# A change to a kernel

A Trainium2 kernel in Tile. Each change is traced through the code before it is run; then its result is given, and at the end why.

## The inputs

From the reference program:

~~~python
D_MODEL = 1024
BATCH = 1
SEQ = 512
DEPTH = 1
MIX_WIDTH = D_MODEL
ATTN_WIDTH = D_MODEL // 2
CONV_WIDTH = MIX_WIDTH - ATTN_WIDTH
HEAD_DIM = 64
N_HEADS = ATTN_WIDTH // HEAD_DIM
ROT_DIM = HEAD_DIM // 4
ROPE_THETA = 500000.0
MOBA_BLOCK = 256
MOBA_TOP_K = 3
Q_CHUNK = 64
CONV_WIDTH_K = 31
D_FF = 4 * D_MODEL
EPS = 1e-6
IN_COLS = 3 * ATTN_WIDTH + 2 * CONV_WIDTH
kernel_name = "hybrid_moba_conformer_parallel_heads"
_drawn_inputs = setup_inputs
def setup_inputs(seed: int = 0) -> dict:
    key = jax.random.key(seed)
    ks = jax.random.split(key, 16)
    f32 = jnp.float32
    L = DEPTH
    nrm = lambda k, shape, fan: jax.random.normal(k, shape, f32) * fan ** -0.5
    return {
        "x": jax.random.normal(ks[0], (BATCH, SEQ, D_MODEL), f32),
        "g_mix_norm": 1.0 + 0.02 * jax.random.normal(ks[1], (L, D_MODEL), f32),
        "w_in": nrm(ks[2], (L, D_MODEL, IN_COLS), D_MODEL),
        "b_glu": 0.02 * jax.random.normal(ks[3], (L, 2 * CONV_WIDTH), f32),
        "w_dw": nrm(ks[4], (L, CONV_WIDTH_K, 1, CONV_WIDTH), CONV_WIDTH_K),
        "b_dw": 0.02 * jax.random.normal(ks[5], (L, CONV_WIDTH), f32),
        "g_conv_ln": 1.0 + 0.02 * jax.random.normal(ks[6], (L, CONV_WIDTH), f32),
        "b_conv_ln": 0.02 * jax.random.normal(ks[7], (L, CONV_WIDTH), f32),
        "w_out": nrm(ks[8], (L, MIX_WIDTH, D_MODEL), MIX_WIDTH),
        "g_mlp_norm": 1.0 + 0.02 * jax.random.normal(ks[9], (L, D_MODEL), f32),
        "w_mlp_in": nrm(ks[10], (L, D_MODEL, D_FF), D_MODEL),
        "w_mlp_out": nrm(ks[11], (L, D_FF, D_MODEL), D_FF),
        "g_final": 1.0 + 0.02 * jax.random.normal(ks[12], (D_MODEL,), f32),
    }
def setup_inputs(seed=0):
    import zlib
    import numpy as np
    out = dict(_drawn_inputs(seed))
    spreads = {}
    factors = {'g_mix_norm': 5.251,
     'b_glu': 17.136,
     'b_dw': 13.095,
     'g_conv_ln': 58.118,
     'b_conv_ln': 22.66,
     'g_mlp_norm': 10.697,
     'g_final': 23.416}
    for name, (base, spread) in spreads.items():
        noise = np.random.default_rng([zlib.crc32(name.encode()), seed]).standard_normal(out[name].shape)
        drawn = base * np.exp(spread * noise) if base else spread * noise
        out[name] = __import__('jax').numpy.asarray(drawn.astype(out[name].dtype))
    for name, factor in factors.items():
        out[name] = (out[name] * factor).astype(out[name].dtype)
    return out
~~~

## The kernel

This version passes the check below.

~~~python
from collections import deque
from contextlib import ExitStack
import numpy as np
import concourse.bass as bass
import concourse.tile as tile
from concourse import mybir
from concourse._compat import with_exitstack
F32 = mybir.dt.float32
FR = mybir.dt.float32r
AF = mybir.ActivationFunctionType
OP = mybir.AluOpType
AX = mybir.AxisListType
P = 128
D = 1024
S = 512
NT = S // P
KD = D // P
AW = 512
CW = 512
NH = 8
HD = 64
HALF = 8
DFF = 4096
TAPS = 31
EPS = 1e-6
MASKED = -(2.0 ** 127)
POOL_BLOCKS = (0, 2)
CHUNK = 8
LAG = 3
PSTEP = 384
PCOLS = 1664
WARM = 24
C_BG = 0
C_BDW = 8
C_GLN = 12
C_BLN = 16
C_WDW = 20
C_COS = C_WDW + 4 * TAPS
C_SIN = C_COS + NT * HALF
C_G = C_SIN + NT * HALF
C_END = C_G + KD
@with_exitstack
def hybrid_layer(ctx: ExitStack, tc: tile.TileContext, x, pack, w_in, w_out, g_mlp, w1, w2, g_fin, out):
    nc = tc.nc
    perm = ctx.enter_context(tc.tile_pool(name="perm", bufs=1))
    psum = ctx.enter_context(tc.tile_pool(name="psum", bufs=8, space=bass.MemoryType.PSUM))
    ctx.enter_context(tc.manual_schedule())
    def acc(name):
        return psum.tile([P, 512], F32, tag="ps", name=name)
    def bank(name):
        return psum.tile([P, 512], F32, tag="ps", name=name)
    def f32(ap):
        return ap.bitcast(F32)
    def stat(name):
        return perm.tile([P, 1], F32, tag="st", name=name, bufs=32)
    def colblock(w, c):
        return w[:, c * P:(c + 1) * P].rearrange("(a p) b -> p a b", p=P)
    def rowpair(w, k, c0):
        return w[k * P:(k + 2) * P, c0:c0 + 512].rearrange("(a p) b -> p a b", p=P)
    srcs = []
    for i in range(4):
        srcs += [colblock(w_in, 16 + i), colblock(w_in, 12 + i)]
    for w in range(3):
        srcs += [rowpair(w_in, k, w * AW) for k in range(0, KD, 2)]
    for k0 in (0, 4):
        for hf in range(2):
            srcs += [rowpair(w_out, k, hf * 512) for k in (k0, k0 + 2)]
    for c in range(DFF // P // CHUNK):
        srcs += [colblock(w1, c * CHUNK + b) for b in range(CHUNK)]
        for hf in range(2):
            srcs += [rowpair(w2, c * CHUNK + k, hf * 512) for k in range(0, CHUNK, 2)]
    raws, parts = {}, {}
    RAW, SPL = 4, 3
    def load_unit():
        n = len(raws)
        if n < len(srcs):
            raw = perm.tile([P, 1024], F32, tag="raw", name=f"raw{n}", bufs=RAW)
            nc.sync.dma_start(raw.rearrange("p (a b) -> p a b", a=srcs[n].shape[1]), srcs[n])
            raws[n] = raw
    def split_unit(hi_eng=None):
        n = len(parts)
        if n < len(srcs):
            hi = perm.tile([P, 1024], FR, tag="wh", name=f"wh{n}", bufs=SPL)
            lo = perm.tile([P, 1024], FR, tag="wl", name=f"wl{n}", bufs=SPL)
            if hi_eng is nc.vector:
                nc.vector.tensor_copy(hi, raws[n])
            else:
                nc.scalar.copy(hi, raws[n])
            nc.vector.tensor_sub(lo, raws[n], f32(hi))
            a = srcs[n].shape[1]
            parts[n] = (hi.rearrange("p (a b) -> p a b", a=a), lo.rearrange("p (a b) -> p a b", a=a))
            load_unit()
    def resident_unit(hi, lo):
        n = len(parts)
        raw = raws[n].rearrange("p (a b) -> p a b", a=srcs[n].shape[1])
        nc.scalar.copy(hi, raw)
        nc.vector.tensor_sub(lo, raw, f32(hi))
        parts[n] = None
        nunit[0] += 1
        load_unit()
    nunit = [0]
    def unit(ahead=2):
        n = nunit[0]
        nunit[0] += 1
        while len(parts) < min(n + 1 + ahead, len(srcs)):
            split_unit()
        return parts[n]
    bgq = {"dve": deque(), "pool": deque()}
    credit = {"dve": 0.0, "pool": 0.0}
    share = {"dve": 0.6, "pool": 0.97}
    def background(us):
        for e, q in bgq.items():
            credit[e] += us * share[e]
            while q and credit[e] >= q[0][0]:
                cost, fn = q.popleft()
                credit[e] -= cost
                fn()
            if not q:
                credit[e] = min(credit[e], 0.0)
    def mm3(ps, sh, sl, mh, ml, first, last):
        nc.tensor.matmul(ps, sh, mh, start=first, stop=False)
        nc.tensor.matmul(ps, sh, ml, start=False, stop=False)
        nc.tensor.matmul(ps, sl, mh, start=False, stop=last)
        background(3 * mh.shape[-1] / 2400)
    xt = [perm.tile([P, D], F32, tag="x", name=f"x{t}", bufs=NT) for t in range(NT)]
    pk = perm.tile([P, C_END], F32, name="pk")
    for t in range(2):
        nc.sync.dma_start(xt[t], x[t * P:(t + 1) * P, :])
    nc.sync.dma_start(pk, pack)
    load_unit()
    load_unit()
    for t in range(2, NT):
        nc.sync.dma_start(xt[t], x[t * P:(t + 1) * P, :])
    load_unit()
    load_unit()
    mhalf = perm.tile([P, 1], F32, name="mhalf")
    nc.gpsimd.memset(mhalf, -0.5)
    ident = perm.tile([P, P], F32, name="ident")
    nc.gpsimd.memset(ident, 1.0)
    nc.gpsimd.affine_select(ident, ident, pattern=[[-1, P]], base=0, channel_multiplier=1,
                            compare_op=OP.is_equal, fill=0.0)
    warm = bank("warm")
    for _ in range(WARM):
        nc.tensor.transpose(warm[:, 0:P], ident, ident)
    identr = perm.tile([P, P], FR, name="identr")
    nc.vector.tensor_copy(identr, ident)
    maskf = perm.tile([P, P], F32, name="maskf")
    nc.gpsimd.memset(maskf, 0.0)
    nc.gpsimd.affine_select(maskf, maskf, pattern=[[-1, P]], base=0, channel_multiplier=1,
                            compare_op=OP.is_ge, fill=MASKED)
    maskr = perm.tile([P, P], FR, name="maskr")
    nc.vector.tensor_copy(maskr, maskf)
    def rsqrt_of(ssq, scale, add, name):
        ms = stat(f"ms_{name}")
        nc.gpsimd.tensor_scalar(ms, ssq, scale, add, op0=OP.mult, op1=OP.add)
        r = stat(f"r_{name}")
        nc.gpsimd.tensor_tensor(r, ms, mhalf, op=OP.pow)
        return r
    phA = ExitStack()
    pa = phA.enter_context(tc.tile_pool(name="pa", bufs=1))
    xh = perm.tile([P, KD, S], FR, tag="xh", name="xh")
    xl = perm.tile([P, KD, S], FR, tag="xl", name="xl")
    def norm1(t):
        xn = pa.tile([P, D], F32, tag="ptah", name=f"xn{t}", bufs=2)
        ssq = stat(f"ssq{t}")
        nc.scalar.activation(xn, xt[t], AF.Square, accum_out=ssq)
        r = rsqrt_of(ssq, 1.0 / D, EPS, f"n1{t}")
        nc.vector.tensor_scalar(xn, xt[t], r, None, op0=OP.mult)
        return xn
    KORD = (0, 2, 4, 6, 1, 3, 5, 7)
    def transpose_half(xns, hf):
        banks = [acc(f"tx{hf}{b}") for b in range(4)]
        for s in range(2):
            for c in KORD:
                nc.tensor.transpose(banks[c // 2][:, (c % 2) * 256 + s * P:(c % 2) * 256 + (s + 1) * P],
                                    xns[s][:, c * P:(c + 1) * P], ident)
        for c in KORD:
            tp = banks[c // 2][:, (c % 2) * 256:(c % 2 + 1) * 256]
            g = pk[:, C_G + c:C_G + c + 1]
            h, l = xh[:, c, hf * 256:(hf + 1) * 256], xl[:, c, hf * 256:(hf + 1) * 256]
            nc.scalar.activation(h, tp, AF.Copy, scale=g)
            nc.vector.scalar_tensor_tensor(l, tp, g, f32(h), op0=OP.mult, op1=OP.subtract)
    def block(ps, w, mh, ml, cols=slice(0, S)):
        for n, k in enumerate(KORD):
            mm3(ps[:, cols], w[0][:, k], w[1][:, k], mh[:, k, cols], ml[:, k, cols], n == 0, n == KD - 1)
    H0, H1 = slice(0, S // 2), slice(S // 2, S)
    xns = [norm1(0), norm1(1)]
    split_unit()
    transpose_half(xns, 0)
    split_unit()
    xns = [norm1(2), norm1(3)]
    hins, accs = {}, {}
    def wtap(i, j):
        c = C_WDW + i * TAPS + j
        return pk[:, c:c + 1]
    def conv_dve(i, j):
        if j == 0:
            nc.vector.tensor_scalar(accs[i], hins[i][:, 0:S], wtap(i, 0), pk[:, C_BDW + i:C_BDW + i + 1],
                                    op0=OP.mult, op1=OP.add)
        else:
            nc.vector.scalar_tensor_tensor(accs[i], hins[i][:, j:j + S], wtap(i, j), accs[i],
                                           op0=OP.mult, op1=OP.add)
    def conv_pool(i, j):
        if j == 0:
            nc.gpsimd.tensor_scalar(accs[i], hins[i][:, 0:S], wtap(i, 0), pk[:, C_BDW + i:C_BDW + i + 1],
                                    op0=OP.mult, op1=OP.add)
        else:
            tmp = pa.tile([P, S], F32, tag="ctmp", name=f"ct{i}_{j}", bufs=3)
            nc.scalar.activation(tmp, hins[i][:, j:j + S], AF.Copy, scale=wtap(i, j))
            nc.gpsimd.tensor_tensor(accs[i], accs[i], tmp, op=OP.add)
    def glu(i, zg, za):
        sg = pa.tile([P, S], F32, tag="sg", name=f"sg{i}", bufs=1)
        nc.scalar.activation(sg, zg, AF.Sigmoid, bias=pk[:, C_BG + 4 + i:C_BG + 5 + i])
        hin = pa.tile([P, TAPS - 1 + S], F32, tag="hin", name=f"hin{i}", bufs=4)
        nc.gpsimd.memset(hin[:, 0:TAPS - 1], 0.0)
        nc.vector.scalar_tensor_tensor(hin[:, TAPS - 1:], za, pk[:, C_BG + i:C_BG + i + 1], sg,
                                       op0=OP.add, op1=OP.mult)
        hins[i] = hin
        accs[i] = pa.tile([P, S], F32, tag="acc", name=f"acc{i}", bufs=4)
        e, fn, cost = ("pool", conv_pool, 1.33) if i in POOL_BLOCKS else ("dve", conv_dve, 0.67)
        for j in range(TAPS):
            bgq[e].append((cost, lambda i=i, j=j: fn(i, j)))
    z = [bank(f"u{n}") for n in range(3)]
    w = [unit(0), unit(1)]
    block(z[0], w[0], xh, xl, H0)
    block(z[1], w[1], xh, xl, H0)
    transpose_half(xns, 1)
    w.append(unit(0))
    block(z[2], w[2], xh, xl, H0)
    for n in range(3):
        block(z[n], w[n], xh, xl, H1)
        if n == 1:
            glu(0, z[0], z[1])
            split_unit()
    for n in range(3, 8):
        zn = bank(f"u{n}")
        block(zn, unit(), xh, xl)
        z.append(zn)
        if n % 2:
            glu(n // 2, z[n - 1], z[n])
    qTh = pa.tile([P, 4, S], FR, name="qTh")
    qTl = pa.tile([P, 4, S], FR, name="qTl")
    kTh = pa.tile([P, 4, S], FR, name="kTh")
    kTl = pa.tile([P, 4, S], FR, name="kTl")
    vh = pa.tile([P, NT, AW], FR, name="vh")
    vl = pa.tile([P, NT, AW], FR, name="vl")
    def kmajor(banks, mh, ml, k, w, kk, first, last):
        for t in range(NT):
            ts = slice(t * P, (t + 1) * P)
            mm3(banks[t], mh[:, k, ts], ml[:, k, ts], w[0][:, kk], w[1][:, kk], first, last)
    def rope(nm, t, ps):
        qf = pa.tile([P, AW], F32, tag="pr", name=f"{nm}f{t}", bufs=LAG + 1)
        nc.scalar.activation(qf, ps, AF.Copy, scale=HD ** -0.5 if nm == "q" else 1.0)
        qv = qf.rearrange("p (h d) -> p h d", h=NH)
        cos = pk[:, C_COS + t * HALF:C_COS + (t + 1) * HALF].unsqueeze(1).to_broadcast([P, NH, HALF])
        sin = pk[:, C_SIN + t * HALF:C_SIN + (t + 1) * HALF].unsqueeze(1).to_broadcast([P, NH, HALF])
        rt = pa.tile([P, 4, NH, HALF], F32, tag="rope", name=f"rp{nm}{t}", bufs=1)
        x1, x2 = qv[:, :, 0:HALF], qv[:, :, HALF:2 * HALF]
        nc.vector.tensor_tensor(rt[:, 0], x1, cos, op=OP.mult)
        nc.vector.tensor_tensor(rt[:, 1], x2, sin, op=OP.mult)
        nc.vector.tensor_tensor(rt[:, 2], x2, cos, op=OP.mult)
        nc.vector.tensor_tensor(rt[:, 3], x1, sin, op=OP.mult)
        nc.vector.tensor_tensor(x1, rt[:, 0], rt[:, 1], op=OP.subtract)
        nc.vector.tensor_tensor(x2, rt[:, 2], rt[:, 3], op=OP.add)
        return qf
    def rope_transpose(nm, t, qf):
        tp = bank(f"tp{nm}{t}")
        for p in range(4):
            nc.tensor.transpose(tp[:, p * P:(p + 1) * P], qf[:, p * P:(p + 1) * P], ident)
        h, l = (qTh, qTl) if nm == "q" else (kTh, kTl)
        tv = tp.rearrange("p (a b) -> p a b", a=4)
        hs, ls = h[:, :, t * P:(t + 1) * P], l[:, :, t * P:(t + 1) * P]
        nc.scalar.copy(hs, tv)
        nc.vector.tensor_sub(ls, tv, f32(hs))
    def project(nm, late):
        banks = [acc(f"{nm}{t}") for t in range(NT)]
        for kp in range(0, KD, 2):
            w = unit()
            for kk in range(2):
                kmajor(banks, xh, xl, kp + kk, w, kk, kp + kk == 0, kp + kk == KD - 1)
                if late:
                    late.popleft()()
        return banks
    def roped(nm, banks):
        qfs = [rope(nm, t, banks[t]) for t in range(NT)]
        return deque(lambda t=t: rope_transpose(nm, t, qfs[t]) for t in range(NT))
    share["dve"] = 0.7
    qb = project("q", deque())
    share["dve"] = 0.42
    kb = project("k", roped("q", qb))
    late = roped("k", kb)
    share["dve"] = 0.2
    vb = [acc(f"v{t}") for t in range(NT)]
    for kp in range(0, KD, 2):
        w = unit(1) if kp < 2 else None
        for kk in range(2):
            k = kp + kk
            if kp < 2:
                kmajor(vb, xh, xl, k, w, kk, k == 0, False)
                late.popleft()()
                late.popleft()()
    slots = [(h, qt) for h in range(NH) for qt in range(NT)]
    scored, probs, pT, tps = {}, {}, {}, {}
    def scores(h, qt):
        p, r0 = h // 2, (h % 2) * HD
        rows = slice(r0, r0 + HD)
        n = (qt + 1) * P
        qs = slice(qt * P, (qt + 1) * P)
        sp = bank(f"s{h}{qt}")
        qh, ql = qTh[rows, p, qs], qTl[rows, p, qs]
        kh, kl = kTh[rows, p, 0:n], kTl[rows, p, 0:n]
        nc.tensor.matmul(sp[:, 0:n], qh, kh, start=True, stop=False)
        nc.tensor.matmul(sp[:, 0:n], qh, kl, start=False, stop=False)
        nc.tensor.matmul(sp[:, 0:n], ql, kh, start=False, stop=False)
        nc.tensor.matmul(sp[:, qs], identr, maskr, start=False, stop=True)
        nm = stat(f"nm{h}{qt}")
        scored[h, qt] = sp, nm
    def row_max(h, qt):
        n = (qt + 1) * P
        sp, nm = scored[h, qt]
        nc.vector.tensor_reduce(nm, sp[:, 0:n], AX.X, OP.max, negate=True)
    def exponentials(h, qt):
        n = (qt + 1) * P
        sp, nm = scored.pop((h, qt))
        pr = pa.tile([P, S], F32, tag="pr", name=f"pr{h}{qt}", bufs=LAG + 1)
        sm = stat(f"sm{h}{qt}")
        nc.scalar.activation(pr[:, 0:n], sp[:, 0:n], AF.Exp, bias=nm, accum_out=sm)
        probs[h, qt] = pr, sm
    def normalise(h, qt):
        n = (qt + 1) * P
        pr, sm = probs[h, qt]
        rs = stat(f"rs{h}{qt}")
        nc.vector.reciprocal(rs, sm)
        nc.gpsimd.tensor_scalar(pr[:, 0:n], pr[:, 0:n], rs, 1.0, op0=OP.mult, op1=OP.mult)
    def prob_transpose(h, qt):
        pr, _ = probs.pop((h, qt))
        tp = bank(f"pt{h}{qt}")
        for j in range(qt + 1):
            nc.tensor.transpose(tp[:, j * P:(j + 1) * P], pr[:, j * P:(j + 1) * P], ident)
        tps[h, qt] = tp
    def key_tiles(pt, qt):
        back = 256 if qt == 3 else 0
        c0 = qt * P - back
        v = pt[:, c0:c0 + PSTEP * (qt + 1)].rearrange("p (a b) -> p a b", b=PSTEP)
        return v[:, :, back:back + P]
    def prob_high(h, qt):
        tp = tps[h, qt]
        if qt == 0:
            pT[h] = [pa.tile([P, PCOLS], FR, tag="ptah", name=f"ph{h}", bufs=2),
                     pa.tile([P, PCOLS], FR, tag="ptal", name=f"pl{h}", bufs=2)]
        nc.scalar.copy(key_tiles(pT[h][0], qt), tp[:, 0:(qt + 1) * P].rearrange("p (a b) -> p a b", b=P))
    def prob_low(h, qt):
        ph, pl = pT[h]
        tv = tps.pop((h, qt))[:, 0:(qt + 1) * P].rearrange("p (a b) -> p a b", b=P)
        nc.vector.tensor_sub(key_tiles(pl, qt), tv, f32(key_tiles(ph, qt)))
    mix, outs = {}, {}
    def values(h):
        p = h // 2
        ph, pl = pT.pop(h)
        op = bank(f"o{h}")
        outs[h] = op
        cs = slice(p * P, (p + 1) * P)
        for j in range(NT):
            q0 = j * P
            seen = slice(PSTEP * j + q0, PSTEP * j + S)
            mm3(op[:, q0:], vh[:, j, cs], vl[:, j, cs], ph[:, seen], pl[:, seen], j == 0, j == NT - 1)
    def mix_high(h):
        rows = slice((h % 2) * HD, (h % 2 + 1) * HD)
        nc.scalar.copy(mix["h"][rows, h // 2], outs[h][rows])
    def mix_low(h):
        p, rows = h // 2, slice((h % 2) * HD, (h % 2 + 1) * HD)
        op = outs.pop(h)
        nc.vector.tensor_sub(mix["l"][rows, p], op[rows], f32(mix["h"][rows, p]))
    ys = {}
    cps, cbs, lnr, yT = {}, {}, {}, {}
    def ln_transpose(t):
        cps[t] = acc(f"cp{t}")
        for i in range(4):
            nc.tensor.transpose(cps[t][:, i * P:(i + 1) * P], accs[i][:, t * P:(t + 1) * P], ident)
    def ln_stats(t):
        st = perm.tile([P, 6], F32, tag="bn", name=f"bn{t}", bufs=2)
        nc.vector.bn_stats(st, cps[t])
        mv = perm.tile([P, 2], F32, tag="mv", name=f"mv{t}", bufs=2)
        nc.vector.bn_aggr(mv, st)
        lnr[t] = mv, rsqrt_of(mv[:, 1:2], 1.0, EPS, f"ln{t}")
    def ln_scale(t):
        mv, r = lnr.pop(t)
        ys[t] = pa.tile([P, CW], F32, tag="hin", name=f"y{t}", bufs=4)
        nc.vector.tensor_scalar(ys[t], cps.pop(t), mv[:, 0:1], r, op0=OP.subtract, op1=OP.mult)
    def ln_back(i):
        cbs[i] = bank(f"cb{i}")
        for t in range(NT):
            nc.tensor.transpose(cbs[i][:, t * P:(t + 1) * P], ys[t][:, i * P:(i + 1) * P], ident)
    def ln_store(i):
        yT[i] = pa.tile([P, S], F32, tag="acc", name=f"yT{i}", bufs=4)
        nc.scalar.copy(yT[i], cbs.pop(i))
    def swish(i):
        nc.scalar.activation(yT[i], yT[i], AF.Silu, bias=pk[:, C_BLN + i:C_BLN + i + 1],
                             scale=pk[:, C_GLN + i:C_GLN + i + 1])
        nc.vector.tensor_copy(mix["h"][:, 4 + i], yT[i])
        nc.vector.tensor_sub(mix["l"][:, 4 + i], yT[i], f32(mix["h"][:, 4 + i]))
    events = []
    def at(place, fn, *args):
        events.append((place, len(events), fn, args))
    U = {}
    def take(n):
        U[n] = unit(0)
    def vmm(k, t):
        w, ts = U[17 + (k - 2) // 2], slice(t * P, (t + 1) * P)
        mm3(vb[t], xh[:, k, ts], xl[:, k, ts], w[0][:, k % 2], w[1][:, k % 2], False, k == KD - 1)
    def v_store(t):
        nc.scalar.copy(vh[:, t], vb[t])
        nc.vector.tensor_sub(vl[:, t], vb[t], f32(vh[:, t]))
    def mix_tiles():
        mix["h"] = perm.tile([P, KD, S], FR, tag="xh", name="mixh")
        mix["l"] = perm.tile([P, KD, S], FR, tag="xl", name="mixl")
    y0, y1 = {}, {}
    def omm(y, t, k, w, kk):
        if t not in y:
            y[t] = acc(f"y0{t}") if y is y0 else bank(f"y1{t}")
        ts = slice(t * P, (t + 1) * P)
        mm3(y[t], mix["h"][:, k, ts], mix["l"][:, k, ts], U[w][0][:, kk], U[w][1][:, kk], k == 0, False)
    def tap(e):
        if bgq[e]:
            bgq[e].popleft()[1]()
    NS = len(slots)
    for i, s in enumerate(slots):
        at(i, scores, *s)
        at(i + 0.2, row_max, *s)
        at(i + 0.6, exponentials, *s)
        at(i + 1.25, normalise, *s)
        at(i + LAG + 0.15, prob_transpose, *s)
        at(i + LAG + 0.4, prob_high, *s)
        at(i + LAG + 0.55, prob_low, *s)
    at(0, take, 17)
    at(0.7, split_unit)
    at(0.7, take, 18)
    at(3.2, split_unit)
    at(3.2, take, 19)
    for j in range(24):
        at(0.3 + j / 3, vmm, 2 + j // 4, j % 4)
    share["dve"] = share["pool"] = 0.0
    for i in range(10):
        at(i + 0.7, tap, "dve")
        at(i + 0.3, tap, "pool")
    at(7.9, mix_tiles)
    for t in range(NT):
        at(8.1 + 0.4 * t, v_store, t)
    for n, place in ((20, 5.7), (21, 18.7), (22, 22.7), (23, 30.6)):
        at(place, split_unit)
        at(place, take, n)
    for j in range(4):
        at(10.4 + 1.5 * j, ln_transpose, j)
        at(10.7 + 1.5 * j, ln_stats, j)
        at(11.5 + 1.5 * j, ln_scale, j)
        at(18.3 + j, ln_back, j)
        at(18.8 + j, ln_store, j)
    for h in range(NH):
        p = max(10.2, 4 * h + 8.3)
        at(p, values, h)
        at(p + 0.9, mix_high, h)
        at(p + 1.1, mix_low, h)
    for k in range(3):
        for j, d in enumerate((0.4, 1.7, 3.4)):
            at(8 * k + 14 + d, omm, y0, j, k, 20 + k // 2, k % 2)
    for k, place in enumerate((28.6, 29.4, 33.5)):
        at(place, omm, y0, 3, k, 20 + k // 2, k % 2)
    for t, place in enumerate((34.5, 35.5, 37, 38)):
        for k in range(3):
            at(place + 0.2 * k, omm, y1, t, k, 22 + k // 2, k % 2)
    for i in range(4):
        at(34.5 + i / 2, swish, i)
    for t in range(NT):
        at(39 + t / 4, omm, y0, t, 3, 21, 1)
        at(40 + t / 4, omm, y1, t, 3, 23, 1)
    events.sort(key=lambda e: e[:2])
    for _, _, fn, args in events:
        fn(*args)
    phA.close()
    pm = ctx.enter_context(tc.tile_pool(name="pm", bufs=1, reuse_waits="tile"))
    gml = perm.tile([P, D], F32, tag="gbc", name="gmlpbc", bufs=1)
    nc.scalar.dma_start(gml, bass.AP(tensor=g_mlp.tensor, offset=g_mlp.offset, ap=[[0, P], [1, D]]))
    c0 = {}
    def half_ssq(t, name):
        hn = pm.tile([P, D], F32, tag="ostage", name=f"{name}{t}", bufs=2)
        ssq = stat(f"ssq0{name}{t}")
        nc.scalar.activation(hn[:, 0:512], xt[t][:, 0:512], AF.Square, accum_out=ssq)
        c0[t] = stat(f"c0{name}{t}")
        nc.gpsimd.tensor_scalar(c0[t], ssq, 1.0 / D, EPS, op0=OP.mult, op1=OP.add)
    def norm(t, g, name, meanwhile=None, done=None):
        hn = pm.tile([P, D], F32, tag="ostage", name=f"{name}n{t}", bufs=2)
        ssq = stat(f"ssq1{name}{t}")
        nc.scalar.activation(hn[:, 512:], xt[t][:, 512:], AF.Square, accum_out=ssq)
        r = rsqrt_of(ssq, 1.0 / D, c0[t], f"{name}{t}")
        if meanwhile:
            meanwhile()
        for hf in range(2):
            cols = slice(hf * 512, (hf + 1) * 512)
            nc.vector.scalar_tensor_tensor(hn[:, cols], xt[t][:, cols], r, g[:, cols], op0=OP.mult, op1=OP.mult)
            if done:
                done(hn, t, cols)
        return hn
    ff = {}
    def ff_tiles(c):
        ff["h"] = pm.tile([P, CHUNK, S], FR, tag="ffh", name=f"ffh{c}")
        ff["l"] = pm.tile([P, CHUNK, S], FR, tag="ffl", name=f"ffl{c}")
    hTh = pm.tile([P, KD, S], FR, name="hTh")
    hTl = pm.tile([P, KD, S], FR, name="hTl")
    ff_tiles("w")
    for n in range(0, CHUNK, 2):
        resident_unit(ff["h"][:, n:n + 2], ff["l"][:, n:n + 2])
    def transpose_tile(t, src):
        tps = [acc(f"th{t}{b}") for b in range(2)]
        for c in range(KD):
            nc.tensor.transpose(tps[c // 4][:, (c % 4) * P:(c % 4 + 1) * P], src[:, c * P:(c + 1) * P], ident)
        return tps
    def store_tile(t, tps):
        for b, tp in enumerate(tps):
            h = hTh[:, 4 * b:4 * b + 4, t * P:(t + 1) * P]
            l = hTl[:, 4 * b:4 * b + 4, t * P:(t + 1) * P]
            tv = tp.rearrange("p (a b) -> p a b", a=4)
            nc.scalar.copy(h, tv)
            nc.vector.tensor_sub(l, tv, f32(h))
    hns = []
    for t in range(NT):
        for hf, ps in ((0, y0[t]), (1, y1[t])):
            cols = slice(hf * 512, (hf + 1) * 512)
            for k in range(4, KD):
                j = hf * 4 + k - 4
                ts = slice(t * P, (t + 1) * P)
                mm3(ps, mix["h"][:, k, ts], mix["l"][:, k, ts], ff["h"][:, j], ff["l"][:, j], False, k == KD - 1)
                if t and hf == 1 and k == 6:
                    th = transpose_tile(t - 1, hns[t - 1])
            if hf == 0 and t < 3:
                split_unit()
            nc.vector.tensor_add(xt[t][:, cols], xt[t][:, cols], ps)
            if hf == 0:
                half_ssq(t, "h")
        if t:
            hns.append(norm(t, gml, "h", lambda: store_tile(t - 1, th)))
        else:
            hns.append(norm(t, gml, "h"))
    NCH = DFF // P // CHUNK
    def relu_square(c, b, ps):
        rl = pm.tile([P, S], F32, tag="rl", name=f"rl{c}_{b}", bufs=2)
        nc.scalar.activation(rl, ps, AF.Relu)
        sq = pm.tile([P, S], F32, tag="sq", name=f"sq{c}_{b}", bufs=2)
        nc.vector.tensor_mul(sq, rl, rl)
        nc.scalar.copy(ff["h"][:, b], sq)
        nc.vector.tensor_sub(ff["l"][:, b], sq, f32(ff["h"][:, b]))
    def store(ot, t, cols):
        nc.sync.dma_start(out[t * P:(t + 1) * P, cols], ot[:, cols])
    gfi = None
    for c in range(NCH):
        ff_tiles(c)
        b0 = 0
        if c == 0:
            w = [unit(0) for n in range(3)]
            z = [bank(f"ff0_{n}") for n in range(3)]
            for n in range(3):
                block(z[n], w[n], hTh, hTl, H0)
                if n == 1:
                    store_tile(3, transpose_tile(3, hns[3]))
            for n in range(3):
                block(z[n], w[n], hTh, hTl, H1)
                relu_square(c, n, z[n])
                if n < 2:
                    split_unit()
            b0 = 3
            gfi = perm.tile([P, D], F32, tag="gbc", name="gfinbc", bufs=1)
            nc.scalar.dma_start(gfi, bass.AP(tensor=g_fin.tensor, offset=g_fin.offset, ap=[[0, P], [1, D]]))
        for b in range(b0, CHUNK):
            ps = bank(f"ff{c}_{b}")
            block(ps, unit(), hTh, hTl)
            relu_square(c, b, ps)
        def zmm(ps, k, t, w, first, last):
            ts = slice(t * P, (t + 1) * P)
            mm3(ps, ff["h"][:, k, ts], ff["l"][:, k, ts], w[0][:, k % 2], w[1][:, k % 2], first, last)
        for hf in range(2):
            cols = slice(hf * 512, (hf + 1) * 512)
            banks = [acc(f"z{c}{hf}{t}") for t in range(NT)]
            final = c == NCH - 1 and hf == 1
            tail = CHUNK - 4 if final else CHUNK
            for kp in range(0, tail, 2):
                w = unit()
                for k in (kp, kp + 1):
                    for t in range(NT):
                        zmm(banks[t], k, t, w, k == 0, k == CHUNK - 1)
            if not final:
                for t in range(NT):
                    nc.vector.tensor_add(xt[t][:, cols], xt[t][:, cols], banks[t])
                    if c == NCH - 1:
                        half_ssq(t, "f")
                continue
            w = [unit(0), unit(1)]
            for t in range(NT):
                for k in range(tail, CHUNK):
                    zmm(banks[t], k, t, w[(k - tail) // 2], False, k == CHUNK - 1)
                nc.vector.tensor_add(xt[t][:, cols], xt[t][:, cols], banks[t])
                norm(t, gfi, "f", done=store)
def _rope_tables():
    inv = np.float32(500000.0) ** (-np.arange(HALF, dtype=np.float32) * np.float32(2.0) / np.float32(2 * HALF))
    ang = np.arange(S, dtype=np.float32)[:, None] * inv.astype(np.float32)[None, :]
    return np.cos(ang).astype(np.float32), np.sin(ang).astype(np.float32)
def kernel(x, g_mix_norm, w_in, b_glu, w_dw, b_dw, g_conv_ln, b_conv_ln, w_out, g_mlp_norm, w_mlp_in,
           w_mlp_out, g_final):
    import concourse.bacc as bacc
    from concourse.bass_utils import run_bass_kernel_spmd
    def arr(a):
        return np.ascontiguousarray(np.asarray(a))
    pack = np.empty((P, C_END), np.float32)
    pack[:, C_BG:C_BG + 8] = arr(b_glu).reshape(8, P).T
    pack[:, C_BDW:C_BDW + 4] = arr(b_dw).reshape(4, P).T
    pack[:, C_GLN:C_GLN + 4] = arr(g_conv_ln).reshape(4, P).T
    pack[:, C_BLN:C_BLN + 4] = arr(b_conv_ln).reshape(4, P).T
    pack[:, C_WDW:C_COS] = arr(w_dw).reshape(TAPS, 4, P).transpose(2, 1, 0).reshape(P, 4 * TAPS)
    cos, sin = _rope_tables()
    pack[:, C_COS:C_SIN] = cos.reshape(NT, P, HALF).transpose(1, 0, 2).reshape(P, NT * HALF)
    pack[:, C_SIN:C_G] = sin.reshape(NT, P, HALF).transpose(1, 0, 2).reshape(P, NT * HALF)
    pack[:, C_G:C_END] = arr(g_mix_norm).reshape(KD, P).T
    arrays = {
        "x": arr(x).reshape(S, D),
        "pack": pack,
        "w_in": arr(w_in).reshape(D, -1),
        "w_out": arr(w_out).reshape(D, D),
        "g_mlp": arr(g_mlp_norm).reshape(1, D),
        "w1": arr(w_mlp_in).reshape(D, DFF),
        "w2": arr(w_mlp_out).reshape(DFF, D),
        "g_fin": arr(g_final).reshape(1, D),
    }
    nc = bacc.Bacc("TRN2", target_bir_lowering=False, num_devices=1)
    args = [nc.dram_tensor(n, a.shape, F32, kind="ExternalInput").ap() for n, a in arrays.items()]
    args.append(nc.dram_tensor("out", (S, D), F32, kind="ExternalOutput").ap())
    with tile.TileContext(nc) as tc:
        hybrid_layer(tc, *args)
    r = run_bass_kernel_spmd(nc, [arrays], core_ids=[0])
    return r.results[0]["out"].reshape(1, S, D)
~~~

## The check

Each version is built for the chip and then run in the instruction-level simulator with its race detector on. The run must end, and the outputs must be finite and agree with the reference within bounds. A version can fail by a data race, a semaphore race, a deadlock, NaN or inf, wrong values, a read of memory that it has not written, or a refusal by the build. The simulator fills memory that was never written with NaN and refuses most reads of bytes that still belong to an earlier tile. Tile gives a tile its slot at its first write; tiles of one tag take their slots in the order in which the code first writes them, while other ready work may be reordered; a deadlock over slots is found when the kernel is built. The race detector takes semaphore waits and drains, with what follows from them, as order. Queue order serves between TensorE's matmuls and transposes, except in the row-tile case below; on another engine it does not order a compute instruction's write after an earlier compute instruction's read, whatever the distance. It also counts as data races, when nothing orders them, two engines on one PSUM bank and 32-partition quadrant, reads included; two matmuls from different row tiles of one tiling mode into one bank and quadrant; and two Pool instructions in which different Q7 cores both read or both write the same 16 partitions, the cores being counted from each operand's start partition. A wait on an engine's compute instruction covers its earlier compute instructions. Most reads of SBUF or PSUM bytes last written under another tensor's name are refused, padding included.

## Change 1, to the kernel above

~~~diff
--- before.py
+++ after.py
@@ -29,7 +29,7 @@
 LAG = 3
 PSTEP = 384
 PCOLS = 1664
-WARM = 24
+WARM = 14
 C_BG = 0
 C_BDW = 8
 C_GLN = 12
@@ -71,22 +71,24 @@
             srcs += [rowpair(w2, c * CHUNK + k, hf * 512) for k in range(0, CHUNK, 2)]
     raws, parts = {}, {}
     RAW, SPL = 4, 3
-    def load_unit():
+    def load_unit(pieces=1):
         n = len(raws)
         if n < len(srcs):
             raw = perm.tile([P, 1024], F32, tag="raw", name=f"raw{n}", bufs=RAW)
-            nc.sync.dma_start(raw.rearrange("p (a b) -> p a b", a=srcs[n].shape[1]), srcs[n])
+            a = srcs[n].shape[1]
+            for i in range(pieces):
+                r = slice(i * a // pieces, (i + 1) * a // pieces)
+                nc.sync.dma_start(raw.rearrange("p (a b) -> p a b", a=a)[:, r], srcs[n][:, r])
             raws[n] = raw
-    def split_unit(hi_eng=None):
+    def split_unit(pieces=1):
         n = len(parts)
         if n < len(srcs):
             hi = perm.tile([P, 1024], FR, tag="wh", name=f"wh{n}", bufs=SPL)
             lo = perm.tile([P, 1024], FR, tag="wl", name=f"wl{n}", bufs=SPL)
-            if hi_eng is nc.vector:
-                nc.vector.tensor_copy(hi, raws[n])
-            else:
-                nc.scalar.copy(hi, raws[n])
-            nc.vector.tensor_sub(lo, raws[n], f32(hi))
+            for i in range(pieces):
+                c = slice(i * 1024 // pieces, (i + 1) * 1024 // pieces)
+                nc.scalar.copy(hi[:, c], raws[n][:, c])
+                nc.vector.tensor_sub(lo[:, c], raws[n][:, c], f32(hi[:, c]))
             a = srcs[n].shape[1]
             parts[n] = (hi.rearrange("p (a b) -> p a b", a=a), lo.rearrange("p (a b) -> p a b", a=a))
             load_unit()
@@ -124,14 +126,16 @@
         background(3 * mh.shape[-1] / 2400)
     xt = [perm.tile([P, D], F32, tag="x", name=f"x{t}", bufs=NT) for t in range(NT)]
     pk = perm.tile([P, C_END], F32, name="pk")
-    for t in range(2):
+    def load_x(t):
         nc.sync.dma_start(xt[t], x[t * P:(t + 1) * P, :])
+    load_x(0)
     nc.sync.dma_start(pk, pack)
+    load_x(1)
+    load_unit(2)
     load_unit()
     load_unit()
-    for t in range(2, NT):
-        nc.sync.dma_start(xt[t], x[t * P:(t + 1) * P, :])
-    load_unit()
+    load_x(2)
+    load_x(3)
     load_unit()
     mhalf = perm.tile([P, 1], F32, name="mhalf")
     nc.gpsimd.memset(mhalf, -0.5)
@@ -160,35 +164,48 @@
     pa = phA.enter_context(tc.tile_pool(name="pa", bufs=1))
     xh = perm.tile([P, KD, S], FR, tag="xh", name="xh")
     xl = perm.tile([P, KD, S], FR, tag="xl", name="xl")
-    def norm1(t):
-        xn = pa.tile([P, D], F32, tag="ptah", name=f"xn{t}", bufs=2)
-        ssq = stat(f"ssq{t}")
-        nc.scalar.activation(xn, xt[t], AF.Square, accum_out=ssq)
-        r = rsqrt_of(ssq, 1.0 / D, EPS, f"n1{t}")
-        nc.vector.tensor_scalar(xn, xt[t], r, None, op0=OP.mult)
-        return xn
-    KORD = (0, 2, 4, 6, 1, 3, 5, 7)
-    def transpose_half(xns, hf):
+    def transpose_half(hf):
         banks = [acc(f"tx{hf}{b}") for b in range(4)]
         for s in range(2):
-            for c in KORD:
-                nc.tensor.transpose(banks[c // 2][:, (c % 2) * 256 + s * P:(c % 2) * 256 + (s + 1) * P],
-                                    xns[s][:, c * P:(c + 1) * P], ident)
-        for c in KORD:
-            tp = banks[c // 2][:, (c % 2) * 256:(c % 2 + 1) * 256]
+            for c in range(KD):
+                nc.tensor.transpose(banks[c % 4][:, c // 4 * 256 + s * P:c // 4 * 256 + (s + 1) * P],
+                                    xt[2 * hf + s][:, c * P:(c + 1) * P], ident)
+        return banks
+    def store_half(hf, banks):
+        for c in range(KD):
+            tp = banks[c % 4][:, c // 4 * 256:(c // 4 + 1) * 256]
             g = pk[:, C_G + c:C_G + c + 1]
             h, l = xh[:, c, hf * 256:(hf + 1) * 256], xl[:, c, hf * 256:(hf + 1) * 256]
             nc.scalar.activation(h, tp, AF.Copy, scale=g)
             nc.vector.scalar_tensor_tensor(l, tp, g, f32(h), op0=OP.mult, op1=OP.subtract)
+    rs, rq = [], []
+    def norm1(t):
+        junk = pa.tile([P, D], F32, tag="ptah", name=f"junk{t}", bufs=2)
+        ssq = stat(f"ssq{t}")
+        nc.scalar.activation(junk, xt[t], AF.Square, accum_out=ssq)
+        r = perm.tile([P, 1], F32, tag="r1", name=f"r1{t}", bufs=NT)
+        ms = stat(f"ms_n1{t}")
+        nc.gpsimd.tensor_scalar(ms, ssq, 1.0 / D, EPS, op0=OP.mult, op1=OP.add)
+        nc.gpsimd.tensor_tensor(r, ms, mhalf, op=OP.pow)
+        q = perm.tile([P, 1], F32, tag="rq", name=f"rq{t}", bufs=NT)
+        nc.gpsimd.tensor_scalar(q, r, HD ** -0.5, 1.0, op0=OP.mult, op1=OP.mult)
+        rs.append(r)
+        rq.append(q)
+    def scales_on_rows():
+        rb = acc("rb")
+        for t in range(NT):
+            nc.tensor.matmul(rb[:, t * P:(t + 1) * P], rs[t].to_broadcast([P, P]), ident, start=True, stop=True)
+        rbc = pa.tile([P, S], F32, tag="osum", name="rbc", bufs=1)
+        nc.scalar.copy(rbc, rb)
+        return rbc
     def block(ps, w, mh, ml, cols=slice(0, S)):
-        for n, k in enumerate(KORD):
-            mm3(ps[:, cols], w[0][:, k], w[1][:, k], mh[:, k, cols], ml[:, k, cols], n == 0, n == KD - 1)
+        for k in range(KD):
+            mm3(ps[:, cols], w[0][:, k], w[1][:, k], mh[:, k, cols], ml[:, k, cols], k == 0, k == KD - 1)
     H0, H1 = slice(0, S // 2), slice(S // 2, S)
-    xns = [norm1(0), norm1(1)]
+    tx = transpose_half(0)
+    split_unit(2)
+    store_half(0, tx)
     split_unit()
-    transpose_half(xns, 0)
-    split_unit()
-    xns = [norm1(2), norm1(3)]
     hins, accs = {}, {}
     def wtap(i, j):
         c = C_WDW + i * TAPS + j
@@ -210,10 +227,12 @@
             nc.gpsimd.tensor_tensor(accs[i], accs[i], tmp, op=OP.add)
     def glu(i, zg, za):
         sg = pa.tile([P, S], F32, tag="sg", name=f"sg{i}", bufs=1)
-        nc.scalar.activation(sg, zg, AF.Sigmoid, bias=pk[:, C_BG + 4 + i:C_BG + 5 + i])
+        nc.vector.tensor_mul(sg, zg, rbc)
+        nc.scalar.activation(sg, sg, AF.Sigmoid, bias=pk[:, C_BG + 4 + i:C_BG + 5 + i])
         hin = pa.tile([P, TAPS - 1 + S], F32, tag="hin", name=f"hin{i}", bufs=4)
         nc.gpsimd.memset(hin[:, 0:TAPS - 1], 0.0)
-        nc.vector.scalar_tensor_tensor(hin[:, TAPS - 1:], za, pk[:, C_BG + i:C_BG + i + 1], sg,
+        nc.vector.tensor_mul(hin[:, TAPS - 1:], za, rbc)
+        nc.vector.scalar_tensor_tensor(hin[:, TAPS - 1:], hin[:, TAPS - 1:], pk[:, C_BG + i:C_BG + i + 1], sg,
                                        op0=OP.add, op1=OP.mult)
         hins[i] = hin
         accs[i] = pa.tile([P, S], F32, tag="acc", name=f"acc{i}", bufs=4)
@@ -221,15 +240,20 @@
         for j in range(TAPS):
             bgq[e].append((cost, lambda i=i, j=j: fn(i, j)))
     z = [bank(f"u{n}") for n in range(3)]
-    w = [unit(0), unit(1)]
+    w = [unit(0), unit(0)]
     block(z[0], w[0], xh, xl, H0)
     block(z[1], w[1], xh, xl, H0)
-    transpose_half(xns, 1)
+    tx = transpose_half(1)
+    split_unit()
+    store_half(1, tx)
     w.append(unit(0))
     block(z[2], w[2], xh, xl, H0)
+    for t in range(NT):
+        norm1(t)
     for n in range(3):
         block(z[n], w[n], xh, xl, H1)
         if n == 1:
+            rbc = scales_on_rows()
             glu(0, z[0], z[1])
             split_unit()
     for n in range(3, 8):
@@ -242,15 +266,14 @@
     qTl = pa.tile([P, 4, S], FR, name="qTl")
     kTh = pa.tile([P, 4, S], FR, name="kTh")
     kTl = pa.tile([P, 4, S], FR, name="kTl")
-    vh = pa.tile([P, NT, AW], FR, name="vh")
-    vl = pa.tile([P, NT, AW], FR, name="vl")
+    vhl = pa.tile([P, NT, NH, 2, HD], FR, name="vhl")
     def kmajor(banks, mh, ml, k, w, kk, first, last):
         for t in range(NT):
             ts = slice(t * P, (t + 1) * P)
             mm3(banks[t], mh[:, k, ts], ml[:, k, ts], w[0][:, kk], w[1][:, kk], first, last)
     def rope(nm, t, ps):
         qf = pa.tile([P, AW], F32, tag="pr", name=f"{nm}f{t}", bufs=LAG + 1)
-        nc.scalar.activation(qf, ps, AF.Copy, scale=HD ** -0.5 if nm == "q" else 1.0)
+        nc.scalar.activation(qf, ps, AF.Copy, scale=rq[t] if nm == "q" else rs[t])
         qv = qf.rearrange("p (h d) -> p h d", h=NH)
         cos = pk[:, C_COS + t * HALF:C_COS + (t + 1) * HALF].unsqueeze(1).to_broadcast([P, NH, HALF])
         sin = pk[:, C_SIN + t * HALF:C_SIN + (t + 1) * HALF].unsqueeze(1).to_broadcast([P, NH, HALF])
@@ -355,22 +378,26 @@
         nc.vector.tensor_sub(key_tiles(pl, qt), tv, f32(key_tiles(ph, qt)))
     mix, outs = {}, {}
     def values(h):
-        p = h // 2
         ph, pl = pT.pop(h)
         op = bank(f"o{h}")
         outs[h] = op
-        cs = slice(p * P, (p + 1) * P)
         for j in range(NT):
-            q0 = j * P
-            seen = slice(PSTEP * j + q0, PSTEP * j + S)
-            mm3(op[:, q0:], vh[:, j, cs], vl[:, j, cs], ph[:, seen], pl[:, seen], j == 0, j == NT - 1)
-    def mix_high(h):
+            seen = slice(PSTEP * j + j * P, PSTEP * j + S)
+            v = vhl[:, j, h].rearrange("p a d -> p (a d)")
+            nc.tensor.matmul(op[:, j * P:], v, ph[:, seen], start=j == 0, stop=False)
+            nc.tensor.matmul(op[:, j * P:], v, pl[:, seen], start=False, stop=j == NT - 1)
+    def mix_sum(h):
         rows = slice((h % 2) * HD, (h % 2 + 1) * HD)
-        nc.scalar.copy(mix["h"][rows, h // 2], outs[h][rows])
-    def mix_low(h):
-        p, rows = h // 2, slice((h % 2) * HD, (h % 2 + 1) * HD)
         op = outs.pop(h)
-        nc.vector.tensor_sub(mix["l"][rows, p], op[rows], f32(mix["h"][rows, p]))
+        low = pa.tile([HD, S], F32, tag="sg", name=f"ol{h}", bufs=1)
+        nc.scalar.copy(low, op[HD:])
+        if h % 2 == 0:
+            outs["sum"] = pa.tile([P, S], F32, tag="osum", name=f"os{h}", bufs=1)
+        nc.vector.tensor_add(outs["sum"][rows], op[0:HD], low)
+    def mix_split(h):
+        hi, lo = mix["h"][:, h // 2], mix["l"][:, h // 2]
+        nc.scalar.copy(hi, outs["sum"])
+        nc.vector.tensor_sub(lo, outs["sum"], f32(hi))
     ys = {}
     cps, cbs, lnr, yT = {}, {}, {}, {}
     def ln_transpose(t):
@@ -409,8 +436,9 @@
         w, ts = U[17 + (k - 2) // 2], slice(t * P, (t + 1) * P)
         mm3(vb[t], xh[:, k, ts], xl[:, k, ts], w[0][:, k % 2], w[1][:, k % 2], False, k == KD - 1)
     def v_store(t):
-        nc.scalar.copy(vh[:, t], vb[t])
-        nc.vector.tensor_sub(vl[:, t], vb[t], f32(vh[:, t]))
+        v = vb[t].rearrange("p (h d) -> p h d", h=NH)
+        nc.scalar.activation(vhl[:, t, :, 0], v, AF.Copy, scale=rs[t])
+        nc.vector.scalar_tensor_tensor(vhl[:, t, :, 1], v, rs[t], f32(vhl[:, t, :, 0]), op0=OP.mult, op1=OP.subtract)
     def mix_tiles():
         mix["h"] = perm.tile([P, KD, S], FR, tag="xh", name="mixh")
         mix["l"] = perm.tile([P, KD, S], FR, tag="xl", name="mixl")
@@ -458,8 +486,9 @@
     for h in range(NH):
         p = max(10.2, 4 * h + 8.3)
         at(p, values, h)
-        at(p + 0.9, mix_high, h)
-        at(p + 1.1, mix_low, h)
+        at(p + 0.9, mix_sum, h)
+        if h % 2:
+            at(p + 1.3, mix_split, h)
     for k in range(3):
         for j, d in enumerate((0.4, 1.7, 3.4)):
             at(8 * k + 14 + d, omm, y0, j, k, 20 + k // 2, k % 2)
@@ -482,24 +511,18 @@
     nc.scalar.dma_start(gml, bass.AP(tensor=g_mlp.tensor, offset=g_mlp.offset, ap=[[0, P], [1, D]]))
     c0 = {}
     def half_ssq(t, name):
-        hn = pm.tile([P, D], F32, tag="ostage", name=f"{name}{t}", bufs=2)
+        sq = pm.tile([P, S], F32, tag="rl", name=f"{name}{t}", bufs=2)
         ssq = stat(f"ssq0{name}{t}")
-        nc.scalar.activation(hn[:, 0:512], xt[t][:, 0:512], AF.Square, accum_out=ssq)
+        nc.scalar.activation(sq, xt[t][:, 0:512], AF.Square, accum_out=ssq)
         c0[t] = stat(f"c0{name}{t}")
         nc.gpsimd.tensor_scalar(c0[t], ssq, 1.0 / D, EPS, op0=OP.mult, op1=OP.add)
-    def norm(t, g, name, meanwhile=None, done=None):
+    def norm_stats(t, name):
         hn = pm.tile([P, D], F32, tag="ostage", name=f"{name}n{t}", bufs=2)
         ssq = stat(f"ssq1{name}{t}")
         nc.scalar.activation(hn[:, 512:], xt[t][:, 512:], AF.Square, accum_out=ssq)
-        r = rsqrt_of(ssq, 1.0 / D, c0[t], f"{name}{t}")
-        if meanwhile:
-            meanwhile()
-        for hf in range(2):
-            cols = slice(hf * 512, (hf + 1) * 512)
-            nc.vector.scalar_tensor_tensor(hn[:, cols], xt[t][:, cols], r, g[:, cols], op0=OP.mult, op1=OP.mult)
-            if done:
-                done(hn, t, cols)
-        return hn
+        return hn, rsqrt_of(ssq, 1.0 / D, c0[t], f"{name}{t}")
+    def norm_scale(hn, t, r, g, cols):
+        nc.vector.scalar_tensor_tensor(hn[:, cols], xt[t][:, cols], r, g[:, cols], op0=OP.mult, op1=OP.mult)
     ff = {}
     def ff_tiles(c):
         ff["h"] = pm.tile([P, CHUNK, S], FR, tag="ffh", name=f"ffh{c}")
@@ -536,10 +559,12 @@
             nc.vector.tensor_add(xt[t][:, cols], xt[t][:, cols], ps)
             if hf == 0:
                 half_ssq(t, "h")
+        hn, r = norm_stats(t, "h")
         if t:
-            hns.append(norm(t, gml, "h", lambda: store_tile(t - 1, th)))
-        else:
-            hns.append(norm(t, gml, "h"))
+            store_tile(t - 1, th)
+        for hf in range(2):
+            norm_scale(hn, t, r, gml, slice(hf * 512, (hf + 1) * 512))
+        hns.append(hn)
     NCH = DFF // P // CHUNK
     def relu_square(c, b, ps):
         rl = pm.tile([P, S], F32, tag="rl", name=f"rl{c}_{b}", bufs=2)
@@ -548,8 +573,16 @@
         nc.vector.tensor_mul(sq, rl, rl)
         nc.scalar.copy(ff["h"][:, b], sq)
         nc.vector.tensor_sub(ff["l"][:, b], sq, f32(ff["h"][:, b]))
-    def store(ot, t, cols):
-        nc.sync.dma_start(out[t * P:(t + 1) * P, cols], ot[:, cols])
+    def final_norm(t, before):
+        ot, r = norm_stats(t, "f")
+        if before:
+            before()
+        def finish():
+            for hf in range(2):
+                cols = slice(hf * 512, (hf + 1) * 512)
+                norm_scale(ot, t, r, gfi, cols)
+                nc.sync.dma_start(out[t * P:(t + 1) * P, cols], ot[:, cols])
+        return finish
     gfi = None
     for c in range(NCH):
         ff_tiles(c)
@@ -593,11 +626,13 @@
                         half_ssq(t, "f")
                 continue
             w = [unit(0), unit(1)]
+            finish = None
             for t in range(NT):
                 for k in range(tail, CHUNK):
                     zmm(banks[t], k, t, w[(k - tail) // 2], False, k == CHUNK - 1)
                 nc.vector.tensor_add(xt[t][:, cols], xt[t][:, cols], banks[t])
-                norm(t, gfi, "f", done=store)
+                finish = final_norm(t, finish)
+            finish()
 def _rope_tables():
     inv = np.float32(500000.0) ** (-np.arange(HALF, dtype=np.float32) * np.float32(2.0) / np.float32(2 * HALF))
     ang = np.arange(S, dtype=np.float32)[:, None] * inv.astype(np.float32)[None, :]
~~~

### Trace

1. Hunks in order.
- `WARM` goes from 24 to 14.
- `load_unit(pieces)` and `split_unit(pieces)` cut DMAs and splits (tags raw, wh, wl), and `hi_eng` goes.
- The x, pack and unit loads are reordered.
- `transpose_half` reads raw `xt` and maps banks by `c % 4`. `store_half` is separate. `norm1` fills tags r1 and rq. `scales_on_rows` adds bank `rb` and tile `rbc` (tag osum). `KORD` goes.
- `glu` multiplies by `rbc`, `rope` scales by `rq`/`rs`, and `vhl` replaces `vh`, `vl`.
- `values`, `mix_sum` and `mix_split` replace the three-product form, and `v_store` scales by `rs[t]`.
- `half_ssq` moves to tag rl. `norm` splits into `norm_stats` and `norm_scale`. `final_norm` defers its finish by one tile.

2. Pieces. A column unit has a = 8, so `pieces=2` gives r = 0:4 and 4:8, which is columns 0:512 and 512:1024. The split slices are the same two. With `pieces=1` the slice is the whole tile. Units 0 to 3 fill the four raw slots, and unit 4 is loaded only after the first split has read raw0. No byte is left out.

3. wh/wl slots (3). Splits 0 and 1 come before the blocks, and `unit(0)` twice asks for 1 then 2 parts. Split 2 sits between the halves and `unit(0)` returns part 2. Split 3 after `n == 1` needs wh0, whose last reader, `block(z[0], ..., H1)`, is already emitted. Does the PE wait on a later instruction there? Its H1 work for n = 2 needs only part 2. No cycle.

4. Transposes. c = 0: bank 0, columns 0:256. c = 3: bank 3, 0:256. c = 4: bank 0, 256:512. c = 7: bank 3, 256:512. s = 0, 1 fill the two 128-column parts. `store_half` reads the same ranges. Source tiles are `xt[0..1]`, then `xt[2..3]`, both loaded. ACT on c+1 and DVE on c fall in different banks, and same-bank pairs are serialised by Tile.

5. PSUM slots. First writes run warm, tx0 x4, u0, u1, tx1 x4, u2, rb, u3. At rb only u0, u1 and u2 must be live, since the tx1 banks are released by `store_half`, emitted earlier. rb is released by one copy. Eight slots suffice.

6. Is deferring the norm right algebraically? `xh` now carries x·g, so each projection lacks r of its token. In `rb`, lhsT[k,m] = r[k] and rhs is the identity, so out[m,n] = r[n]. Four matmuls fill columns 0:128 to 384:512, each with `start=True`. Each clears the bank's bits but not its data, as the Trainium skill's PSUM page states, and none accumulates later. For u blocks tokens lie on columns, so `rbc` fits. For q, k, v tokens lie on partitions, so `rs[t]` fits, and `rq` carries r/8. All four projection kinds are scaled exactly once.

7. Who writes `rs` before use? `norm1(0..3)` is emitted before the H1 blocks, `scales_on_rows` after the first two of them. `normalise` assigns its own local `rs`, so the outer list survives. `rbc` is assigned in the enclosing function before the first `glu` call. The junk tiles have no reader; tag ptah's two slots turn over on the write alone.

8. `glu` operands: `tensor_mul(sg, zg, rbc)` has one PSUM input. The second product writes hin[30:542], then runs in place at equal addresses. Sigmoid in place waits on the DVE write through Tile. The new matmuls call no `background`, and the calls that `values` no longer makes ran with both shares at 0.0, so conv taps still finish as before.

9. `vhl` is [128, 4, 8, 2, 64]. `v_store` writes plane 0 and plane 1 for all 8 heads from a [P, 8, 64] PSUM view. In `values`, `vhl[:, j, h]` is 128 contiguous columns, 64 high and 64 low. j = 0 covers 512 columns with start, j = 2 covers 256:512, j = 3 covers 384:512 and stops. Rows 0:64 hold vh·(ph+pl) and rows 64:128 hold vl·(ph+pl), and their sum is the head output. The formerly omitted low·low term only helps accuracy.

10. `mix_sum`: ACT reads PSUM partitions 64:128 into `low` at 0:64, a 64-partition start on a quadrant boundary. DVE adds op[0:64] (PSUM) to `low` (SBUF) and writes rows 0:64 or 64:128. Only one input is SBUF, so the skill's two-quadrant hang does not apply. DVE waits on `low`, hence on the ACT read of the bank.

11. Are sums complete before the split and `omm`? h = 0 sums at 11.1, h = 1 at 13.2, split at 13.6, omm k = 0 at 14.4. h = 3: split 21.6, omm 22.4. h = 5: split 29.6, omm 30.4; t = 3 at 33.5. h = 7: split 37.6, omm 39. osum is rewritten at 17.2, after 13.6, and `rbc` was last read in `glu(3)`. For the `low` tiles the single-slot sg tag turns over DVE read to ACT write, emitted in order.

12. Space. perm in bytes: x 16384, pk 864, raw 16384, wh+wl 24576, ident/mask 2048, mhalf 32, xh+xl 32768, st 1024, bn+mv 128, gbc 4096, r1+rq 256: 98560. pa: ptah+ptal 26624, ctmp 6144, sg 2048, hin 8704, acc 8192, q/k 32768, vhl 16384, pr 8192, rope 1024, osum 2048: 112128. The sum is 210688 against about 208 KiB, leaving about 2,100. The skill's figure is approximate, so a small doubt remains.

13. MLP side. `half_ssq` writes a [P,512] rl tile, two slots, no reader. ostage: when tile t is first written, at most t-1 is live. For "h", t-2 was transposed during t-1's loop. For "f", t-2's finish was emitted inside `final_norm(t-1)`. Two slots suffice. Closures bind `ot`, `r`, `t` per call, `gfi` is set at c = 0, and the last `finish()` stores tile 3. Stat tiles in flight stay well below 32.

14. Forecast. No fault was followed to a failure. The riskiest new access is the half-partition sum through `low` and `outs["sum"]`; the order 13.2, 13.6, 14.4 and Tile's waits close it. The tight SBUF total and the zero-step stationary operand in `rb` are the residual doubts. The version is expected to pass.

Verdict before the run: it passes the check (chance of passing: 84 in 100).

### Result

The version passed the check.

## Why change 1 passed

A near version deadlocked:

~~~text
DeadlockException: Deadlock detected!
Tile wh3_243 (needed by I-245, InstTensorCopy from kernel.py::90) is waiting for a slot of tag 'wh' of pool 'perm' (bufs=3); all of that tag's slots are held by wh0_136, wh1_160, wh2_169.
Tile raw7_247 (needed by I-248, InstDMACopy from kernel.py::81) is waiting for a slot of tag 'raw' of pool 'perm' (bufs=4); all of that tag's slots are held by raw3_80, raw4_142, raw5_164, raw6_173.
If the tiles on a line above must be live at the same time, raise bufs= for their tag or give some of them another tag.
  line 669, in kernel: with tile.TileContext(nc) as tc:
~~~

From that version to this one:

~~~diff
--- before.py
+++ after.py
@@ -241,5 +241,5 @@
             bgq[e].append((cost, lambda i=i, j=j: fn(i, j)))
     z = [bank(f"u{n}") for n in range(3)]
-    w = [unit(0), unit(1)]
+    w = [unit(0), unit(0)]
     block(z[0], w[0], xh, xl, H0)
     block(z[1], w[1], xh, xl, H0)
~~~

The easiest place to break was the new `split_unit()` between `tx = transpose_half(1)` and `store_half(1, tx)`, since tags wh and wl have `SPL` = 3 slots. Parts 0 and 1 are split before the blocks. With `w = [unit(0), unit(0)]`, the second call has n = 1 and asks for 2 parts, so it splits nothing. The added split therefore makes part 2 in a free third slot, and `w.append(unit(0))` finds it ready. Part 3 is first split inside `n == 1`, after the H1 block of `z[0]`, the last reader of wh0, has been emitted.

The near version's `unit(1)` asks for min(1 + 1 + 1, len(srcs)) = 3 parts, so part 2 is made early and the added split makes part 3. That needs wh0's slot, which is held until the H1 block of `z[0]`. The block needs the second half of `xh`, written by `store_half(1, tx)`, emitted after the split. The message shows it: wh3 waits on wh0, wh1 and wh2. raw7 waits because raw3 is released only by the split of part 3. The named InstTensorCopy is likely the hi copy in `split_unit`.

The rule of slots and first-write order comes from the check; the cycle comes from the code. The original kernel also had `unit(1)`, which made part 2, but no further split between that call and the store of its second half.

On a chip. No chip run of this version is shown, and a pass in the simulator leaves that open.

The trace in hindsight. Step 3 decided it: "asks for 1 then 2 parts" and "Split 2 sits between the halves" are exactly what differs from the near version. It also places split 3 after the H1 block that last reads wh0, which recounts correctly. The schedule times 13.2, 13.6, 14.4, 17.2 and 37.6 recount, as do 98560, 112128 and the roughly 2,100 bytes left. The result settles the two doubts of step 14: the SBUF total was accepted by the build, and the zero-step stationary operand in `rb` was accepted and gave right values in the simulator. Step 14 named the `mix_sum` path as riskiest; no printed run shows a fault there, while the near run shows one at the prefetch of step 3.

To carry over. When a change under `tc.manual_schedule()` adds a prefetching split ahead of the code that writes the other matmul operand on the same engines, recount how many parts the earlier `unit(ahead)` calls have already made, and check that the new part needs no slot whose last reader depends on that later write.
